# A change to a kernel

A Trainium2 kernel in Tile. Each change is traced through the code before it is run; then its result is given, and at the end why.

## The inputs

From the reference program:

~~~python
D_MODEL = 1024
BATCH = 1
SEQ = 1024
DEPTH = 1
DEC_BATCH = 8
DEC_SEQ = 16
PAST_LEN = 512
CHUNK = 64
EPS = 1e-6
SSD_HEADS = 16
SSD_HEAD_DIM = 64
D_SSM = SSD_HEADS * SSD_HEAD_DIM
SSD_GROUPS = 2
D_STATE = 128
CONV_W = 4
D_CONV = D_SSM + 2 * SSD_GROUPS * D_STATE
FOX_HEADS = 8
FOX_HEAD_DIM = 64
D_FOX = FOX_HEADS * FOX_HEAD_DIM
Q_BLOCK = 128
D_MIX = D_SSM + D_FOX
SPLIT_SIZES = (D_SSM, D_CONV, SSD_HEADS, D_FOX, D_FOX, D_FOX, FOX_HEADS)
D_IN_PROJ = sum(SPLIT_SIZES)
D_FF = 4 * D_MODEL
kernel_name = "hybrid_ssd_fox_streaming_step"
_first_inputs = setup_inputs
_narrow_inputs = setup_inputs
~~~

The reference program's inputs, by name, type and shape:

~~~text
x_prompt: float32 [1, 1024, 1024]
x_sample: float32 [8, 16, 1024]
cache_k: float32 [1, 8, 512, 8, 64]
cache_v: float32 [1, 8, 512, 8, 64]
cache_logf: float32 [1, 8, 512, 8]
state_ssm: float32 [1, 8, 16, 64, 128]
state_conv: float32 [1, 8, 3, 1536]
norm1_w: float32 [1, 1024]
w_in: float32 [1, 1024, 4120]
conv_w: float32 [1, 4, 1536]
conv_b: float32 [1, 1536]
dt_bias: float32 [1, 16]
A_log: float32 [1, 16]
D_skip: float32 [1, 16]
ssd_norm_w: float32 [1, 1024]
f_bias: float32 [1, 8]
q_norm_w: float32 [1, 64]
k_norm_w: float32 [1, 64]
w_out: float32 [1, 1536, 1024]
norm2_w: float32 [1, 1024]
w_up: float32 [1, 1024, 4096]
w_down: float32 [1, 4096, 1024]
~~~

## The kernel

This version passes the check below. Parts that the changes do not touch are left out, as marked.

~~~python
from contextlib import contextmanager
import concourse.bass as bass
import concourse.tile as tile
from concourse import mybir
F32 = mybir.dt.float32
F32R = mybir.dt.float32r
I32 = mybir.dt.int32
AF = mybir.ActivationFunctionType
ALU = mybir.AluOpType
AX = mybir.AxisListType
PSUM = bass.MemoryType.PSUM
DRAM = bass.MemoryType.DRAM
P = 128
D_MODEL = 1024
SEQ = 1024
NB = 8
TS = 16
PAST = 512
T = SEQ + NB * TS
NT = T // P
NTP = SEQ // P
TB = 384
NTB = T // TB
KD = D_MODEL // P
HS = 16
HF = 8
DF = 4096
EPS = 1e-6
NEG = -1e30
class Trunk:
    def __init__(self, nc, tc, I, O):
        self.nc, self.tc, self.I, self.O = nc, tc, I, O
        self.n = 0
    def pool(self, name, bufs=1, side="left", space=None):
        kw = dict(name=name, bufs=bufs, reuse_waits="tile")
        if space is not None:
            kw["space"] = space
        else:
            kw["side"] = side
        g = self.tc.tile_pool(**kw)
        return g
    def t(self, pool, shape, dt, tag, bufs=None):
        self.n += 1
        kw = {} if bufs is None else {"bufs": bufs}
        return pool.tile(shape, dt, tag=tag, name=f"{tag}_{self.n}", **kw)
    @contextmanager
    def later(self, by=1000000):
        self.tc.cur_priority += by
        try:
            yield
        finally:
            self.tc.cur_priority -= by
    def rsqrt(self, pool, v, out, n):
        nc = self.nc
        ti = self.t(pool, [P, n], I32, "rs_i")
# ... lines 56 to 61 left out
        for it in range(3):
            nc.vector.tensor_tensor(a, y, y, op=ALU.mult)
            nc.vector.tensor_tensor(a, a, xh, op=ALU.mult)
            nc.vector.scalar_tensor_tensor(out if it == 2 else y, a, 1.5, y, op0=ALU.add, op1=ALU.mult)
    def split(self, src, n, raw_pool, pool, tag, bufs, lo="v"):
        nc = self.nc
        raw = self.t(raw_pool, [P, n], F32, "wraw")
        nc.sync.dma_start(raw, src)
        w = self.t(pool, [P, 2, n], F32R, tag, bufs)
        nc.scalar.activation(w[:, 0, :], raw, AF.Copy)
        eng = nc.vector if lo == "v" else nc.gpsimd
        eng.tensor_tensor(w[:, 1, :], raw, w[:, 0, :].bitcast(F32), op=ALU.subtract)
        return w
    def mm(self, out, lhsT, rhs, start, stop):
        self.nc.tensor.matmul(out, lhsT, rhs, start=start, stop=stop)
    def consts(self):
        nc, I = self.nc, self.I
        p = self.cp0
# ... lines 80 to 101 left out
        nc.sync.dma_start(self.w1, I["n1w"])
    def load_x(self, tb, pr):
        nc, I = self.nc, self.I
        xh = self.t(self.xp, [P, 2, KD, TB], F32R, f"xh{tb}")
# ... lines 106 to 130 left out
        with self.later():
            self.bcast_tok(pr, r, self.r1b[:, tb * TB:(tb + 1) * TB])
    def bcast_tok(self, pool, r, out):
        nc = self.nc
        ps = self.t(self.ps, [P, 512], F32, "t")
        for j in range(3):
            dg = self.t(pool, [P, P], F32, "diag", 2)
            nc.vector.tensor_scalar(dg, self.c["ident"], r[:, j:j + 1], None, op0=ALU.mult)
            self.mm(ps[:, j * P:(j + 1) * P], self.c["ones"], dg, True, True)
        nc.scalar.activation(out, ps[:, :TB], AF.Copy)
    def qkv(self):
        nc, I, O, c = self.nc, self.I, self.O, self.c
        dp = self.dp
# ... lines 144 to 146 left out
        with self.pool("wq", 6, "right") as wp, self.pool("wqr", 3, "right") as wr, \
# ... lines 148 to 152 left out
            for g in range(4):
# ... lines 154 to 198 left out
                for i in range(NT):
# ... lines 200 to 203 left out
                    if i % 4 == 3:
                        half, i0 = i // 4, i - 3
                        for w in range(2):
# ... lines 207 to 209 left out
                            if w == 0:
# ... lines 211 to 214 left out
                                for h in range(2):
                                    for e in range(2):
                                        nc.sync.dma_start(
                                            self.Qd[g][i0:i0 + 4, 64 * e:64 * e + 64, h, :, :].rearrange("i p l t -> p i (l t)"),
                                            st[64 * h:64 * h + 64].rearrange("p i l t -> p i (l t)").bitcast(F32))
                            else:
                                st = self.t(p2, [P, 2, 512], F32R, "kst")
                                nc.scalar.activation(st[:, 0, :], ps, AF.Copy)
                                nc.vector.tensor_tensor(st[:, 1, :], ps, st[:, 0, :].bitcast(F32), op=ALU.subtract)
                                for h in range(2):
                                    for e in range(2):
                                        nc.sync.dma_start(self.KSd[g][h, 64 * e:64 * e + 64, half * 512:(half + 1) * 512],
                                                          st[64 * h:64 * h + 64, e, :].bitcast(F32))
                nc.sync.dma_start(O["kx"][:, :, sl].rearrange("i p d -> p i d"), qkv[:, :, 128:256])
                ps = self.t(self.ps, [P, 512], F32, "t")
                nc.tensor.transpose(ps[:, 0:P], qkv[:, NT - 1, 0:P], c["ident"])
                nc.tensor.transpose(ps[:, P:2 * P], qkv[:, NT - 1, P:2 * P], c["ident"])
                nc.vector.tensor_copy(self.qTs[:, g, :], ps[:, 0:P])
                nc.vector.tensor_copy(self.kTs[:, g, :], ps[:, P:2 * P])
                nc.scalar.activation(self.vs[:, g, :], qkv[:, NT - 1, 256:384], AF.Copy)
    def gates(self):
        nc, I, O, c = self.nc, self.I, self.O, self.c
        with self.pool("g1", 1) as p:
            N = NT * 24
            fl = lambda a: a.rearrange("p a b -> p (a b)")
            y = self.dtf
            nc.vector.tensor_tensor(y, y, self.bias24.unsqueeze(1).to_broadcast([P, NT, 24]), op=ALU.add)
            e = self.t(p, [P, N], F32, "e")
            z = self.t(p, [P, N], F32, "z")
            z2 = self.t(p, [P, N], F32, "z2")
            q = self.t(p, [P, N], F32, "q")
            yf = fl(y)
            nc.vector.tensor_scalar(e, yf, -1.0, None, op0=ALU.mult)
            nc.vector.tensor_tensor(e, e, yf, op=ALU.min)
            nc.scalar.activation(e, e, AF.Exp)
            nc.vector.tensor_scalar(z, e, 2.0, None, op0=ALU.add)
            nc.vector.reciprocal(z, z)
            nc.vector.tensor_tensor(z, z, e, op=ALU.mult)
            nc.vector.tensor_tensor(z2, z, z, op=ALU.mult)
            nc.vector.tensor_scalar(q, z2, 1.0 / 19, None, op0=ALU.mult)
            for m in (17, 15, 13, 11, 9, 7, 5, 3):
                nc.vector.scalar_tensor_tensor(q, q, 1.0 / m, z2, op0=ALU.add, op1=ALU.mult)
            nc.vector.tensor_scalar(z, z, 2.0, None, op0=ALU.mult)
            nc.vector.scalar_tensor_tensor(q, q, 1.0, z, op0=ALU.add, op1=ALU.mult)
            q3 = q.rearrange("p (a b) -> p a b", b=24)
            nc.vector.scalar_tensor_tensor(self.dt, y[:, :, 0:16], 0.0, q3[:, :, 0:16], op0=ALU.max, op1=ALU.add)
            nc.vector.scalar_tensor_tensor(self.lf, y[:, :, 16:24], 0.0, q3[:, :, 16:24], op0=ALU.min, op1=ALU.subtract)
            nc.gpsimd.dma_start(O["lf"], self.lf)
    def scans(self):
        nc, I, c = self.nc, self.I, self.c
        cp, dp = self.cp, self.dp
        with self.pool("sc1", 1) as p:
            al = self.t(p, [P, HS], F32, "al")
            nc.sync.dma_start(al, I["alog"].partition_broadcast(P))
            nc.scalar.activation(al, al, AF.Exp)
            dA = self.t(p, [P, NT, HS], F32, "dA")
            nc.vector.scalar_tensor_tensor(dA, self.dt, -1.0, al.unsqueeze(1).to_broadcast([P, NT, HS]),
                                           op0=ALU.mult, op1=ALU.mult)
            dAs = self.t(p, [P, NB, HS], F32, "dAs")
# ... lines 274 to 277 left out
            fl = lambda a: a.rearrange("p a b -> p (a b)")
            self.mm(ps[:, 0:128], c["tri"], fl(dA[:, 0:NTP, :]), True, True)
            self.mm(ps[:, 128:144], c["btri"], dA[:, NTP, :], True, True)
            self.mm(ps[:, 144:272], c["ones"], fl(dA[:, 0:NTP, :]), True, True)
            self.mm(ps[:, 272:288], c["bon"], dA[:, NTP, :], True, True)
            self.mm(ps[:, 288:416], c["ones"], fl(dAs), True, True)
            acs = self.acs
            tot = self.t(p, [P, 272], F32, "tot")
            nc.vector.tensor_copy(fl(acs), ps[:, 0:144])
            nc.vector.tensor_scalar(fl(self.nacs), fl(acs), -1.0, None, op0=ALU.mult)
            nc.vector.tensor_copy(tot, ps[:, 144:416])
            nc.vector.tensor_tensor(fl(self.tail), tot[:, 0:144], fl(acs), op=ALU.subtract)
            nc.vector.tensor_scalar(fl(self.tail), fl(self.tail), 0.0, None, op0=ALU.min)
            nc.scalar.activation(fl(self.tail), fl(self.tail), AF.Exp)
            nc.scalar.activation(fl(self.dec), tot[:, 0:128], AF.Exp)
            nc.scalar.activation(fl(self.decs), tot[:, 144:272], AF.Exp)
            self.acsTd = self.t(dp, [NT * HS, P], F32, "acsTd")
            pt = self.t(self.ps, [P, 512], F32, "t")
            nc.tensor.transpose(pt[:, 0:P], fl(acs)[:, 0:128], c["ident"])
# ... lines 297 to 307 left out
            ps = self.t(self.ps, [P, 512], F32, "s")
            self.mm(ps[:, 0:64], c["tri"], fl(lf[:, 0:NTP, :]), True, False)
            self.mm(ps[:, 0:64], c["ones"], fl(pre), False, True)
            self.mm(ps[:, 64:72], c["btri"], lf[:, NTP, :], True, True)
            nc.vector.tensor_copy(fl(self.cF), ps[:, 0:64])
            cn = self.t(p, [P, HF], F32, "cn")
# ... lines 314 to 319 left out
            cT = self.t(p, [P, 3 * P], F32, "cT")
            nc.vector.tensor_scalar(cT[0:64, 0:P], pt[0:64, 0:P], -1.0, None, op0=ALU.mult)
            nc.vector.tensor_copy(cT[0:HF, P:2 * P], pt[0:HF, P:2 * P])
            nc.vector.tensor_scalar(cT[0:HF, 2 * P:3 * P], pt[0:HF, P:2 * P], -1.0, None, op0=ALU.mult)
            nc.sync.dma_start(self.ncTd, cT[0:64, 0:P])
            nc.sync.dma_start(self.cnTd[0], cT[0:HF, P:2 * P])
# ... lines 326 to 332 left out
            ps = self.t(self.ps, [P, 512], F32, "s")
            self.mm(ps[:, 0:256], c["sl"], fl(lc), True, False)
            self.mm(ps[:, 0:256], c["ones"], fl(suf), False, True)
            nk = self.t(p, [P, 4, NB * HF], F32, "nk")
            nc.vector.tensor_copy(fl(nk), ps[:, 0:256])
# ... lines 338 to 343 left out
            nc.sync.dma_start(self.nckTd, nT)
    def dense_in(self, order):
        nc, I, O, c = self.nc, self.I, self.O, self.c
        dp = self.dp
        wp, wr, p = self.wp, self.wr, self.dtmp
        for cb in order:
            ws = [self.split(I["wch"][cb, :, h * 512:(h + 1) * 512], 512, wr, wp, "wc", 4, "vg"[h]) for h in range(2)]
            isz = cb < 8
            if not isz:
# ... lines 353 to 359 left out
            for tb in range(NTB):
                ps = self.t(self.ps, [P, 512], F32, "d")
                xh = self.xh[tb]
                for k in range(KD):
                    w = ws[k // 4]
                    o = (k % 4) * P
                    self.mm(ps[:, :TB], w[:, 0, o:o + P], xh[:, 0, k, :], k == 0, False)
                    self.mm(ps[:, :TB], w[:, 0, o:o + P], xh[:, 1, k, :], False, False)
                    self.mm(ps[:, :TB], w[:, 1, o:o + P], xh[:, 0, k, :], False, k == KD - 1)
                with self.later(-1010000):
                    if isz:
                        nc.vector.tensor_tensor(xr[:, tb * TB:(tb + 1) * TB], ps[:, :TB],
# ... lines 372 to 397 left out
            if isz:
                nc.sync.dma_start(self.zD[cb // 4][:, cb % 4].rearrange("c p t -> p c t"),
                                  th.rearrange("p (c t) -> p c t", t=TB))
                yield 11.7
                continue
            if b < 8:
# ... lines 404 to 406 left out
            nc.sync.dma_start(dst.rearrange("c p t -> p c t"), th.rearrange("p (c t) -> p c t", t=P))
            yield 11.7
    def fox_prompt(self):
        nc, c = self.nc, self.c
        with self.pool("fx", 2) as p:
            for g in range(4):
# ... lines 413 to 422 left out
                for i in range(NTP):
                    W = (i + 1) * P
# ... lines 425 to 430 left out
                    for h in range(2):
                        D = self.t(p, [P, SEQ], F32, "D", 4)
# ... lines 433 to 435 left out
                                                fill=NEG, base=0, channel_multiplier=1)
                        np_ = (W + 511) // 512
                        for a in range(np_):
                            lo, hi = a * 512, min(W, a * 512 + 512)
                            ps = self.t(self.ps, [P, 512], F32, "s")
                            self.mm(ps[:, :hi - lo], q[:, h, 0, :], ks[h][:, lo:hi], True, False)
                            self.mm(ps[:, :hi - lo], q[:, h, 1, :], ks[h][:, lo:hi], False, True)
                            nc.vector.tensor_tensor_reduce(D[:, lo:hi], ps[:, :hi - lo], D[:, lo:hi], 1.0, -3.4e38,
                                                           op0=ALU.add, op1=ALU.max, accum_out=sm[:, 4 * h + a:4 * h + a + 1])
                        nm = sm[:, 4 * h + 2:4 * h + 3]
                        nc.vector.tensor_reduce(nm, sm[:, 4 * h:4 * h + np_], axis=AX.X, op=ALU.max, negate=True)
                        sl = sm[:, 4 * h + 3:4 * h + 4]
                        nc.scalar.activation(D[:, :W], D[:, :W], AF.Exp, bias=nm, accum_out=sl)
                        nc.vector.reciprocal(sl, sl)
                        if h == 0:
                            nc.gpsimd.tensor_scalar(D[:, :W], D[:, :W], sl, 1.0, op0=ALU.mult, op1=ALU.mult)
                        else:
                            nc.scalar.activation(D[:, :W], D[:, :W], AF.Copy, scale=sl)
                        pt = self.t(p, [P, SEQ], F32, "pt", 3)
                        for a in range(np_):
                            lo, hi = a * 512, min(W, a * 512 + 512)
                            ps = self.t(self.ps, [P, 512], F32, "t")
                            for j in range(lo, hi, P):
                                nc.tensor.transpose(ps[:, j - lo:j - lo + P], D[:, j:j + P], c["ident"])
                            if h == 0:
                                nc.scalar.activation(pt[:, lo:hi], ps[:, :hi - lo], AF.Copy)
                            else:
                                nc.vector.tensor_copy(pt[:, lo:hi], ps[:, :hi - lo])
                        pts.append(pt)
                    o = (i % 4) * P
                    for j in range(i + 1):
                        for h in range(2):
                            self.mm(po[64 * h:64 * h + 64, o:o + P], v[:, j, 64 * h:64 * h + 64],
                                    pts[h][:, j * P:(j + 1) * P], j == 0, j == i)
                    if i % 4 == 3:
                        st = self.t(p, [P, 2, 512], F32R, "st", 1)
                        nc.scalar.activation(st[:, 0, :], po, AF.Copy)
                        nc.vector.tensor_tensor(st[:, 1, :], po, st[:, 0, :].bitcast(F32), op=ALU.subtract)
                        nc.sync.dma_start(self.mFd[g][:, :, (i - 3) * P:(i + 1) * P], st.bitcast(F32))
                    yield 0.7 * (i + 1)
    def fox_sample(self):
        nc, I, c = self.nc, self.I, self.c
        with self.pool("fs", 2) as p:
            qb = self.t(p, [P, 4, NB, 32], F32, "qb", 1)
            nc.gpsimd.memset(qb, 0.0)
            q4 = self.qTs.rearrange("p g (b t) -> p g b t", t=TS)
            nc.vector.tensor_copy(qb[0:64, :, :, 0:TS], q4[0:64])
            nc.vector.tensor_copy(qb[64:128, :, :, TS:32], q4[64:128])
            cq = self.t(p, [P, NB], F32, "cq", 1)
            nbn = self.t(p, [P, NB, TS], F32, "nbn", 1)
            mk = self.t(p, [P, TS], F32, "mk", 1)
            mk0 = self.t(p, [TS, TS], F32, "mk0", 1)
            nc.gpsimd.memset(mk0, 0.0)
            nc.gpsimd.affine_select(mk0, mk0, pattern=[[-1, TS]], compare_op=ALU.is_ge, fill=NEG, base=0, channel_multiplier=1)
            mkd = self.t(self.dp, [TS, TS], F32, "mkd")
            nc.sync.dma_start(mkd, mk0)
            for h in range(HF):
                sl = slice(h * TS, (h + 1) * TS)
                nc.sync.dma_start(cq[sl, :], self.cnTd[0, h].rearrange("(b t) -> t b", t=TS))
                nc.sync.dma_start(nbn[sl].rearrange("p b t -> p (b t)"), self.cnTd[1, h].partition_broadcast(TS))
                nc.sync.dma_start(mk[sl, :], mkd)
            psn = self.t(self.ps, [P, 512], F32, "s")
            for b in range(NB):
                for g in range(4):
                    self.mm(psn[32 * g:32 * g + 32, b * TS:(b + 1) * TS], qb[:, g, b, :],
                            self.kTs[:, g, b * TS:(b + 1) * TS], True, True)
            ln = self.t(p, [P, NB, TS], F32, "ln", 1)
            nc.vector.tensor_tensor(nbn, nbn, cq.unsqueeze(2).to_broadcast([P, NB, TS]), op=ALU.add)
            nc.vector.tensor_tensor(nbn, nbn, mk.unsqueeze(1).to_broadcast([P, NB, TS]), op=ALU.add)
            nc.vector.tensor_tensor(ln, nbn, psn[:, 0:P].rearrange("p (b t) -> p b t", t=TS), op=ALU.add)
            oS = self.t(p, [P, 4, P], F32, "oS", 1)
            for b in range(NB):
                kt = self.t(p, [P, 4, PAST], F32, "kt")
                nc.sync.dma_start(kt, I["ckT"][b])
                v = self.t(p, [P, 4, 512], F32, "cv")
                nc.sync.dma_start(v, I["cv"][b])
                D = self.t(p, [P, PAST + P], F32, "D")
                for h in range(HF):
                    nc.sync.dma_start(D[h * TS:(h + 1) * TS, 0:PAST], self.nckTd[b * HF + h].partition_broadcast(TS))
                nc.gpsimd.memset(D[:, PAST:], 0.0)
                ps = self.t(self.ps, [P, 512], F32, "s")
                for g in range(4):
                    self.mm(ps[32 * g:32 * g + 32, :], qb[:, g, b, :], kt[:, g, :], True, True)
                sm = self.t(p, [P, 8], F32, "sm")
                nc.vector.tensor_scalar(D[:, 0:PAST], D[:, 0:PAST], cq[:, b:b + 1], None, op0=ALU.add)
                nc.vector.tensor_tensor_reduce(D[:, 0:PAST], ps, D[:, 0:PAST], 1.0, -3.4e38,
                                               op0=ALU.add, op1=ALU.max, accum_out=sm[:, 0:1])
                nc.vector.tensor_reduce(sm[:, 1:2], ln[:, b, :], axis=AX.X, op=ALU.max)
                nc.vector.tensor_reduce(sm[:, 2:3], sm[:, 0:2], axis=AX.X, op=ALU.max, negate=True)
                nc.scalar.activation(D[:, 0:PAST], D[:, 0:PAST], AF.Exp, bias=sm[:, 2:3], accum_out=sm[:, 3:4])
                dn = D[:, PAST + b * TS:PAST + (b + 1) * TS]
                nc.scalar.activation(dn, ln[:, b, :], AF.Exp, bias=sm[:, 2:3], accum_out=sm[:, 4:5])
                nc.vector.tensor_tensor(sm[:, 5:6], sm[:, 3:4], sm[:, 4:5], op=ALU.add)
                nc.vector.reciprocal(sm[:, 5:6], sm[:, 5:6])
                nc.vector.tensor_scalar(D, D, sm[:, 5:6], None, op0=ALU.mult)
                pt = self.t(p, [P, 5, P], F32, "pt")
                ps = self.t(self.ps, [P, 512], F32, "t")
# ... lines 533 to 549 left out
                nc.vector.tensor_copy(oS[64:128, :, b * TS:(b + 1) * TS], p4[64:128, :, TS:32])
                yield 3.4
            st = self.t(p, [P, 2, 4, P], F32R, "st", 1)
            nc.scalar.activation(st[:, 0], oS, AF.Copy)
            nc.vector.tensor_tensor(st[:, 1], oS, st[:, 0].bitcast(F32), op=ALU.subtract)
            for g in range(4):
                nc.sync.dma_start(self.mFd[g][:, :, SEQ:T], st[:, :, g, :].bitcast(F32))
            yield 0.1
    def ssd(self, g):
        nc, I, O, c = self.nc, self.I, self.O, self.c
        p = self.sp
        acsT = self.acsTd.rearrange("(c h) t -> c h t", h=HS)
        yg = self.yg[g]
        st = None
        for ch in range(NT):
            smp = ch == NTP
# ... lines 566 to 571 left out
            M = self.t(p, [P, 8, P], F32, "M", 2)
            nc.sync.dma_start(M, acsT[ch, 8 * g:8 * g + 8, :].partition_broadcast(P))
            E = self.t(p, [P, 4, P], F32, "E", 2)
# ... lines 575 to 578 left out
            ps = self.t(self.ps, [P, 512], F32, "t")
            self.mm(ps[:, 0:P], bt, ct, True, True)
            nc.tensor.transpose(ps[:, P:2 * P], bt, c["ident"])
            cb = self.t(p, [P, P], F32, "cb", 2)
# ... lines 583 to 594 left out
            for j in range(4):
                nc.tensor.transpose(ps[:, j * P:(j + 1) * P], x[:, j, :], c["ident"])
            xd = self.t(p, [P, 8, 64], F32, "xd", 2)
            nc.vector.tensor_tensor(xd, ps.rearrange("p (h d) -> p h d", d=64),
                                    self.dt[:, ch, 8 * g:8 * g + 8].unsqueeze(2).to_broadcast([P, 8, 64]), op=ALU.mult)
            xt = self.t(p, [P, 8, 64], F32, "xt", 2)
            nc.gpsimd.tensor_tensor(xt, xd, self.tail[:, ch, 8 * g:8 * g + 8].unsqueeze(2).to_broadcast([P, 8, 64]), op=ALU.mult)
            xtf = xt.rearrange("p h d -> p (h d)")
            pd = self.t(self.ps, [P, 512], F32, "o")
            for j in range(4):
                for e in range(2):
                    h = 2 * j + e
                    self.mm(pd[64 * e:64 * e + 64, j * P:(j + 1) * P], xd[:, h, :], M[:, h, :], True, True)
            ygc = yg[:, :, ch * P:(ch + 1) * P]
            pd4 = pd.rearrange("p (a b) -> p a b", b=P)
            if ch > 0:
                po = self.t(self.ps, [P, 512], F32, "s")
                if not smp:
                    for j in range(4):
                        self.mm(po[:, j * P:(j + 1) * P], st[:, j * P:(j + 1) * P], ct, True, True)
                else:
                    for b in range(NB):
                        sb = self.t(p, [P, 512], F32, "sb", 2)
                        nc.sync.dma_start(sb, I["ssT"][b, :, g * 512:(g + 1) * 512])
                        for j in range(4):
                            o = j * P + b * TS
                            self.mm(po[:, o:o + TS], sb[:, j * P:(j + 1) * P], ct[:, b * TS:(b + 1) * TS], True, True)
                        bkb = self.t(p, [P, P], F32, "bkb", 2)
                        nc.vector.tensor_scalar(bkb, bk, c["bon"][:, b * TS:b * TS + 1], None, op0=ALU.mult)
                        pn = self.t(self.ps, [P, 512], F32, "t")
                        self.mm(pn, bkb, xtf, True, True)
                        s8 = sb.rearrange("p (h d) -> p h d", d=64)
                        nc.gpsimd.tensor_tensor(s8, s8, self.decs[:, b, 8 * g:8 * g + 8].unsqueeze(2).to_broadcast([P, 8, 64]), op=ALU.mult)
                        nc.vector.tensor_tensor(sb, pn, sb, op=ALU.add)
                        nc.sync.dma_start(O["sssm"][b, :, g * 512:(g + 1) * 512], sb)
                nc.vector.tensor_tensor(ygc, po.rearrange("p (a b) -> p a b", b=P), E, op=ALU.mult)
                nc.vector.tensor_tensor(ygc, pd4, ygc, op=ALU.add)
            else:
                nc.scalar.activation(ygc, pd4, AF.Copy)
            if not smp:
                pn = self.t(self.ps, [P, 512], F32, "t")
                self.mm(pn, bk, xtf, True, True)
                sn = self.t(p, [P, 512], F32, "st", 2)
                if ch == 0:
                    nc.vector.tensor_copy(sn, pn)
                else:
                    nc.gpsimd.tensor_tensor(sn.rearrange("p (h d) -> p h d", d=64), st.rearrange("p (h d) -> p h d", d=64),
                                            self.dec[:, ch, 8 * g:8 * g + 8].unsqueeze(2).to_broadcast([P, 8, 64]), op=ALU.mult)
                    nc.vector.tensor_tensor(sn, pn, sn, op=ALU.add)
                st = sn
                if ch == NTP - 1:
                    nc.sync.dma_start(O["pssm"][:, g * 512:(g + 1) * 512], st)
            yield 7.0 if not smp else 18.0
    def mix_fox(self):
        nc = self.nc
        mx = self.t(self.mxp, [P, 2, 4, T], F32R, "mx")
        for g in range(4):
            nc.sync.dma_start(mx[:, :, g, :].bitcast(F32), self.mFd[g])
        return mx
    def mix_ssd(self, g):
        nc = self.nc
        p = self.mtp
        mx = self.t(self.mxp, [P, 2, 4, T], F32R, "mx")
        for tb in range(NTB):
            ts = slice(tb * TB, (tb + 1) * TB)
            y = self.yg[g][:, :, ts]
            z = self.t(p, [P, 4, TB], F32, "z", 1)
            nc.sync.dma_start(z, self.zD[g][tb].rearrange("j p t -> p j t"))
            x = self.t(p, [P, 4, TB], F32, "x", 1)
            for j in range(3):
                nc.sync.dma_start(x[:, :, j * P:(j + 1) * P], self.xD[g][3 * tb + j].rearrange("b p t -> p b t"))
            for j in range(4):
                nc.vector.scalar_tensor_tensor(y[:, j, :], x[:, j, :], self.dsk[:, 4 * g + j:4 * g + j + 1], y[:, j, :],
                                               op0=ALU.mult, op1=ALU.add)
            nc.vector.tensor_tensor(y, y, z, op=ALU.mult)
            nc.scalar.activation(z, y, AF.Square)
            sq = self.t(p, [P, TB], F32, "sq", 1)
            nc.vector.tensor_reduce(sq, z.rearrange("p j t -> p t j"), axis=AX.X, op=ALU.add)
            v = self.t(p, [P, 3], F32, "v", 2)
            rv = self.t(p, [P, 3], F32, "rv", 2)
            ps = self.t(self.ps, [P, 512], F32, "t")
            for j in range(3):
                self.mm(ps[:, j:j + 1], sq[:, j * P:(j + 1) * P], self.c["ones"][:, 0:1], True, True)
            nc.vector.tensor_scalar(v, ps[:, 0:3], 1.0 / 512, EPS, op0=ALU.mult, op1=ALU.add)
            self.rsqrt(p, v, rv, 3)
            rb = self.t(p, [P, TB], F32, "rb", 2)
            self.bcast_tok(p, rv, rb)
            for j in range(4):
                s = y[:, j, :]
                nc.vector.scalar_tensor_tensor(s, s, self.snw[:, 4 * g + j:4 * g + j + 1], rb, op0=ALU.mult, op1=ALU.mult)
            nc.scalar.activation(mx[:, 0, :, ts], y, AF.Copy)
            nc.vector.tensor_tensor(mx[:, 1, :, ts], y, mx[:, 0, :, ts].bitcast(F32), op=ALU.subtract)
        return mx
    def out_part(self, part, mx, last):
        nc = self.nc
        for m in range(KD):
            w = self.split(self.I["wo"][part, :, m * 512:(m + 1) * 512], 512, self.wr3, self.wp3, "wo", 3, "g")
            for tb in range(NTB):
                ts = slice(tb * TB, (tb + 1) * TB)
                ps = self.t(self.ps, [P, 512], F32, "d")
                for k in range(4):
                    o = k * P
                    self.mm(ps[:, :TB], w[:, 0, o:o + P], mx[:, 0, k, ts], k == 0, False)
                    self.mm(ps[:, :TB], w[:, 0, o:o + P], mx[:, 1, k, ts], False, False)
                    self.mm(ps[:, :TB], w[:, 1, o:o + P], mx[:, 0, k, ts], False, k == 3)
                xx = self.x2[tb][:, m, :]
                nc.vector.tensor_tensor(xx, ps[:, :TB], xx, op=ALU.add)
                if last:
                    self.norm2_block(tb, m)
            yield 5.9
    def norm2_block(self, tb, m):
        nc = self.nc
        p = self.n2p
# ... lines 708 to 717 left out
        if m == KD - 1:
            ps = self.t(self.ps, [P, 512], F32, "t")
            for j in range(3):
                self.mm(ps[:, j:j + 1], acc[:, j * P:(j + 1) * P], self.c["ones"][:, 0:1], True, True)
            v = self.t(p, [P, 3], F32, "n2v", 2)
            rv = self.t(p, [P, 3], F32, "n2r", 2)
# ... lines 724 to 726 left out
    def mlp(self):
        nc, I, O = self.nc, self.I, self.O
        NG = DF // 512
        with self.pool("mw", 5) as wp, self.pool("mr", 3) as wr, self.pool("mh", 6) as hp, self.pool("mt", 2) as p:
            hid = {}
            def up(f):
                ws = [self.split(I["wu"][f, :, i * 512:(i + 1) * 512], 512, wr, wp, "w", 5) for i in range(2)]
                h = hid[f] = self.t(hp, [P, 2, T], F32R, "h")
                for tb in range(NTB):
                    ps = self.t(self.ps, [P, 512], F32, "d")
                    xw = self.xw[tb]
                    for k in range(KD):
                        o = (k % 4) * P
                        w = ws[k // 4]
                        self.mm(ps[:, :TB], w[:, 0, o:o + P], xw[:, 0, k, :], k == 0, False)
                        self.mm(ps[:, :TB], w[:, 0, o:o + P], xw[:, 1, k, :], False, False)
                        self.mm(ps[:, :TB], w[:, 1, o:o + P], xw[:, 0, k, :], False, k == KD - 1)
                    ts = slice(tb * TB, (tb + 1) * TB)
                    r = self.t(p, [P, TB], F32, "r")
# ... lines 746 to 748 left out
                    nc.gpsimd.tensor_tensor(h[:, 1, ts], r, h[:, 0, ts].bitcast(F32), op=ALU.subtract)
            def down(g):
                for m in range(KD):
                    w = self.split(I["wd"][g, :, m * 512:(m + 1) * 512], 512, wr, wp, "w", 5)
                    for tb in range(NTB):
                        ts = slice(tb * TB, (tb + 1) * TB)
                        ps = self.t(self.ps, [P, 512], F32, "s")
                        for k in range(4):
                            o = k * P
                            h = hid[4 * g + k]
                            self.mm(ps[:, :TB], w[:, 0, o:o + P], h[:, 0, ts], k == 0, False)
                            self.mm(ps[:, :TB], w[:, 0, o:o + P], h[:, 1, ts], False, False)
                            self.mm(ps[:, :TB], w[:, 1, o:o + P], h[:, 0, ts], False, k == 3)
                        xx = self.x2[tb][:, m, :]
                        nc.vector.tensor_tensor(xx, ps[:, :TB], xx, op=ALU.add)
# ... lines 764 to 769 left out
            for g in range(NG):
# ... lines 771 to 774 left out
                if g + 1 < NG:
                    up(4 * g + 6)
                    up(4 * g + 7)
    def weave(self, dense, chain):
        for _ in chain:
            pass
        with self.later():
            for _ in dense:
                pass
    def build(self):
        nc, tc, I, O = self.nc, self.tc, self.I, self.O
        from contextlib import ExitStack
        from itertools import chain
        with ExitStack() as es:
            self.cp0 = es.enter_context(self.pool("const0"))
            c1 = ExitStack()
            self.cp = cp = c1.enter_context(self.pool("const1"))
            self.dp = dp = es.enter_context(self.tc.tile_pool(name="dram", bufs=1, space=DRAM))
            self.ps = es.enter_context(self.pool("psum", 2, space=PSUM))
            self.consts()
            ld = lambda nm, shape, src: (lambda t: (nc.sync.dma_start(t, src), t)[1])(self.t(cp, shape, F32, nm))
            self.rstd1 = self.t(cp, [P, NT], F32, "rstd1")
            self.rstd2 = self.t(cp, [P, NT], F32, "rstd2")
            self.rg = [self.t(cp, [P, NT], F32, f"rg{g}") for g in range(2)]
            self.rgr = [self.t(cp, [P, NT], F32, f"rgr{g}") for g in range(2)]
            self.r1b = self.t(cp, [P, T], F32, "r1b")
            self.dtf = self.t(cp, [P, NT, 24], F32, "dtf")
            self.dt = self.t(cp, [P, NT, HS], F32, "dt")
            self.lf = self.t(cp, [P, NT, HF], F32, "lf")
            self.acs = self.t(cp, [P, NT, HS], F32, "acs")
            self.nacs = self.t(cp, [P, NT, HS], F32, "nacs")
            self.tail = self.t(cp, [P, NT, HS], F32, "tail")
            self.dec = self.t(cp, [P, NTP, HS], F32, "dec")
            self.decs = self.t(cp, [P, NB, HS], F32, "decs")
            self.cF = self.t(cp, [P, NTP, HF], F32, "cF")
            self.bias24 = self.t(cp, [P, 24], F32, "bias24")
            nc.sync.dma_start(self.bias24, I["bias24"].partition_broadcast(P))
            self.cwh = ld("cwh", [P, 12, 4], I["cw"])
            self.cbh = ld("cbh", [P, 12], I["cb"])
            self.cprev = ld("cprev", [P, 12, NB, 3], I["sconv"])
            self.dsk = ld("dsk", [P, 8], I["dsk"])
            self.snw = ld("snw", [P, 8], I["snw"])
            self.w2 = self.t(self.cp0, [P, KD], F32, "w2")
            nc.sync.dma_start(self.w2, I["n2w"])
            nc.vector.tensor_scalar(self.cwh, self.cwh, 0.5, None, op0=ALU.mult)
            nc.vector.tensor_scalar(self.cbh, self.cbh, 0.5, None, op0=ALU.mult)
            self.pcv = self.t(cp, [P, 12, 3], F32, "pcv")
            self.scv = self.t(cp, [P, 12, NB, 3], F32, "scv")
            self.qTs = self.t(cp, [P, 4, P], F32, "qTs")
            self.kTs = self.t(cp, [P, 4, P], F32, "kTs")
            self.vs = self.t(cp, [P, 4, P], F32, "vs")
            self.xD = [self.t(dp, [NT, 4, P, P], F32, f"xD{g}") for g in range(2)]
            self.zD = [self.t(dp, [NTB, 4, P, TB], F32, f"zD{g}") for g in range(2)]
            self.bcD = [self.t(dp, [NT, P, P], F32, f"bcD{g}") for g in range(4)]
            self.mFd = [self.t(dp, [P, 2, T], F32, f"mFd{g}") for g in range(4)]
            xs = ExitStack()
            self.xp = xs.enter_context(self.pool("xh", 1, "right"))
            self.qkv()
            self.scans()
            ws = ExitStack()
            self.wp = ws.enter_context(self.pool("wc", 5, "right"))
            self.wr = ws.enter_context(self.pool("wcr", 3, "right"))
            with self.pool("dx", 1, "right") as self.dtmp:
                fox = chain(self.fox_prompt(), self.fox_sample())
                self.weave(self.dense_in([16, 17, 18, 19] + list(range(8, 16))), fox)
            nc.sync.dma_start(O["pconv"], self.pcv)
            nc.sync.dma_start(O["sconv_o"], self.scv)
            self.yg = [None, None]
            y0 = ExitStack()
            p = y0.enter_context(self.pool("yg0", 1))
            self.yg[0] = self.t(p, [P, 4, T], F32, "yg0")
            ss = ExitStack()
            self.sp = ss.enter_context(self.pool("ssd", 2))
            with self.pool("dz", 1, "right") as self.dtmp:
                self.r1bh = self.t(self.dtmp, [P, T], F32, "r1bh")
                nc.vector.tensor_scalar(self.r1bh, self.r1b, 0.5, None, op0=ALU.mult)
                self.weave(self.dense_in(list(range(8))), self.ssd(0))
            ws.close()
            xs.close()
            x2s, y1, ws = ExitStack(), ExitStack(), ExitStack()
            x2p = x2s.enter_context(self.pool("x2", 1, "right"))
            self.x2 = []
            for tb in range(NTB):
                x2 = self.t(x2p, [P, KD, TB], F32, f"x2{tb}")
                nc.sync.dma_start(x2, I["xT"][tb])
                self.x2.append(x2)
            self.wp3 = ws.enter_context(self.pool("wo", 3, "right"))
            self.wr3 = ws.enter_context(self.pool("wor", 2, "right"))
            self.mxp = ws.enter_context(self.pool("mx", 1, "right"))
            p = y1.enter_context(self.pool("yg1", 1, "right"))
            self.yg[1] = self.t(p, [P, 4, T], F32, "yg1")
            self.mtp = y1.enter_context(self.pool("mt", 2, "right"))
            def outs():
                yield from self.out_part(0, self.mix_fox(), False)
                yield from self.out_part(1, self.mix_ssd(0), False)
            self.weave(outs(), self.ssd(1))
            ss.close()
            y0.close()
            mx = self.mix_ssd(1)
            y1.close()
            c1.close()
            with self.pool("xw", 1) as xwp:
                self.r2b = self.t(xwp, [P, T], F32, "r2b")
                self.xw = [self.t(xwp, [P, 2, KD, TB], F32R, f"xw{tb}") for tb in range(NTB)]
                with self.pool("n2", 1) as self.n2p:
                    self.n2a = [self.t(self.n2p, [P, TB], F32, f"n2a{tb}") for tb in range(NTB)]
                    for _ in self.out_part(2, mx, True):
                        pass
                ws.close()
                self.mlp()
            x2s.close()
def layout(inp):
    import numpy as np
    g = {k: np.asarray(v) for k, v in inp.items()}
    a = {}
    x = np.concatenate([g["x_prompt"].reshape(SEQ, D_MODEL), g["x_sample"].reshape(NB * TS, D_MODEL)], 0)
    a["xT"] = x.T.reshape(KD, P, NTB, TB).transpose(2, 1, 0, 3)
    w = g["w_in"][0]
    oz, oc, od, oq, ok, ov, of = 0, 1024, 2560, 2576, 3088, 3600, 4112
    gs = []
    for i in range(4):
        cols = [w[:, o + i * P:o + (i + 1) * P] for o in (oq, ok, ov)]
        if i == 0:
            cols = [w[:, od:od + 16], w[:, of:of + 8]] + cols
        m = np.concatenate(cols, 1)
        gs.append(m.reshape(KD, P, -1).transpose(1, 0, 2).reshape(P, -1))
    a["wq0"] = gs[0]
    a["wq"] = np.stack(gs[1:])
    ch = w[:, :2560].reshape(KD, P, 20, P).transpose(2, 1, 0, 3)
    a["wch"] = ch.reshape(20, P, KD * P)
    a["n1w"] = g["norm1_w"][0].reshape(KD, P).T
    a["qkw"] = np.stack([g["q_norm_w"][0], g["k_norm_w"][0]])
    a["wo"] = g["w_out"][0].reshape(3, 4, P, KD, P)[[2, 0, 1]].transpose(0, 2, 3, 1, 4).reshape(3, P, -1)
    a["wu"] = g["w_up"][0].reshape(KD, P, DF // P, P).transpose(2, 1, 0, 3).reshape(DF // P, P, -1)
    a["wd"] = g["w_down"][0].reshape(DF // 512, 4, P, KD, P).transpose(0, 2, 3, 1, 4).reshape(DF // 512, P, -1)
    a["n2w"] = g["norm2_w"][0].reshape(KD, P).T
    a["alog"] = g["A_log"][0]
    a["clf"] = g["cache_logf"][0].reshape(NB, 4, P, HF).transpose(2, 1, 0, 3).reshape(P, 4, NB * HF)
    a["ckT"] = g["cache_k"][0].reshape(NB, PAST, 4, P).transpose(0, 3, 2, 1)
    a["cv"] = g["cache_v"][0].reshape(NB, 4, P, 512).transpose(0, 2, 1, 3)
    a["ssT"] = g["state_ssm"][0].reshape(NB, 1024, P).transpose(0, 2, 1)
    a["sconv"] = g["state_conv"][0].reshape(NB, 3, 12, P).transpose(3, 2, 0, 1)
# ... lines 917 to 922 left out
OUTS = {"yT": (D_MODEL, T), "kx": (NT, P, 512), "vx": (NT, P, 512), "lf": (P, NT, HF), "pssm": (P, 1024),
        "sssm": (NB, P, 1024), "pconv": (P, 12, 3), "sconv_o": (P, 12, NB, 3)}
def kernel(**inputs):
    import numpy as np
    import concourse.bacc as _bacc
    from concourse.bass_utils import run_bass_kernel_spmd as _run
    nc = _bacc.Bacc("TRN2", target_bir_lowering=False, num_devices=1)
    arrays = layout(inputs)
    I = {k: nc.dram_tensor("in_" + k, v.shape, mybir.dt.from_np(v.dtype), kind="ExternalInput").ap()
         for k, v in arrays.items()}
    O = {k: nc.dram_tensor("out_" + k, s, F32, kind="ExternalOutput").ap() for k, s in OUTS.items()}
    with tile.TileContext(nc, schedule_with_timeline_sim=True) as tc:
        Trunk(nc, tc, I, O).build()
    res = _run(nc, [{"in_" + k: v for k, v in arrays.items()}], core_ids=[0]).results[0]
# ... lines 937 to 952 left out
~~~

## The check

Each version is built for the chip and then run in the instruction-level simulator with its race detector on. The run must end, and the outputs must be finite and agree with the reference within bounds. A version can fail by a data race, a semaphore race, a deadlock, NaN or inf, wrong values, a read of memory that it has not written, or a refusal by the build. The simulator fills memory that was never written with NaN and refuses most reads of bytes that still belong to an earlier tile. Tile gives a tile its slot at its first write; tiles of one tag take their slots in the order in which the code first writes them, while other ready work may be reordered; a deadlock over slots is found when the kernel is built.

## Change 1, to the kernel above

~~~diff
--- before.py
+++ after.py
@@ -475,7 +475,8 @@
                     yield 0.7 * (i + 1)
     def fox_sample(self):
         nc, I, c = self.nc, self.I, self.c
-        with self.pool("fs", 2) as p:
+        p = self.fsp
+        if True:
             qb = self.t(p, [P, 4, NB, 32], F32, "qb", 1)
             nc.gpsimd.memset(qb, 0.0)
             q4 = self.qTs.rearrange("p g (b t) -> p g b t", t=TS)
@@ -634,7 +635,7 @@
             if not smp:
                 pn = self.t(self.ps, [P, 512], F32, "t")
                 self.mm(pn, bk, xtf, True, True)
-                sn = self.t(p, [P, 512], F32, "st", 2)
+                sn = self.t(p, [P, 512], F32, f"st{g}", 2)
                 if ch == 0:
                     nc.vector.tensor_copy(sn, pn)
                 else:
@@ -835,23 +836,30 @@
             self.wp = ws.enter_context(self.pool("wc", 5, "right"))
             self.wr = ws.enter_context(self.pool("wcr", 3, "right"))
             with self.pool("dx", 1, "right") as self.dtmp:
-                fox = chain(self.fox_prompt(), self.fox_sample())
-                self.weave(self.dense_in([16, 17, 18, 19] + list(range(8, 16))), fox)
+                self.weave(self.dense_in([16, 17, 18, 19] + list(range(8, 16))), self.fox_prompt())
             nc.sync.dma_start(O["pconv"], self.pcv)
             nc.sync.dma_start(O["sconv_o"], self.scv)
-            self.yg = [None, None]
-            y0 = ExitStack()
-            p = y0.enter_context(self.pool("yg0", 1))
-            self.yg[0] = self.t(p, [P, 4, T], F32, "yg0")
-            ss = ExitStack()
-            self.sp = ss.enter_context(self.pool("ssd", 2))
-            with self.pool("dz", 1, "right") as self.dtmp:
+            with self.pool("dz", 1, "right") as self.dtmp, self.later():
                 self.r1bh = self.t(self.dtmp, [P, T], F32, "r1bh")
                 nc.vector.tensor_scalar(self.r1bh, self.r1b, 0.5, None, op0=ALU.mult)
-                self.weave(self.dense_in(list(range(8))), self.ssd(0))
+                for _ in self.dense_in(list(range(8))):
+                    pass
             ws.close()
             xs.close()
-            x2s, y1, ws = ExitStack(), ExitStack(), ExitStack()
+            y0, ss = ExitStack(), ExitStack()
+            p = y0.enter_context(self.pool("yg", 1))
+            self.yg = [self.t(p, [P, 4, T], F32, f"yg{g}") for g in range(2)]
+            self.sp = ss.enter_context(self.pool("ssd", 2))
+            with self.pool("fs", 2, "right") as self.fsp:
+                fs = self.fox_sample()
+                sd = [self.ssd(0), self.ssd(1)]
+                for i in range(NT):
+                    next(fs, None)
+                    for q in sd:
+                        next(q)
+                for _ in chain(fs, *sd):
+                    pass
+            x2s, ws = ExitStack(), ExitStack()
             x2p = x2s.enter_context(self.pool("x2", 1, "right"))
             self.x2 = []
             for tb in range(NTB):
@@ -861,17 +869,15 @@
             self.wp3 = ws.enter_context(self.pool("wo", 3, "right"))
             self.wr3 = ws.enter_context(self.pool("wor", 2, "right"))
             self.mxp = ws.enter_context(self.pool("mx", 1, "right"))
-            p = y1.enter_context(self.pool("yg1", 1, "right"))
-            self.yg[1] = self.t(p, [P, 4, T], F32, "yg1")
-            self.mtp = y1.enter_context(self.pool("mt", 2, "right"))
-            def outs():
-                yield from self.out_part(0, self.mix_fox(), False)
-                yield from self.out_part(1, self.mix_ssd(0), False)
-            self.weave(outs(), self.ssd(1))
+            with self.later():
+                for _ in self.out_part(0, self.mix_fox(), False):
+                    pass
             ss.close()
+            with self.pool("mt", 2) as self.mtp:
+                for _ in self.out_part(1, self.mix_ssd(0), False):
+                    pass
+                mx = self.mix_ssd(1)
             y0.close()
-            mx = self.mix_ssd(1)
-            y1.close()
             c1.close()
             with self.pool("xw", 1) as xwp:
                 self.r2b = self.t(xwp, [P, T], F32, "r2b")
~~~

### Trace

1. Hunks in order.
 - `fox_sample`: the private `with self.pool("fs", 2)` becomes `p = self.fsp`, and `if True:` keeps the indentation. Tags and shapes are unaltered.
 - `ssd`: the state tile's tag goes from `"st"` to `f"st{g}"`, two slots each.
 - First half of `build`: only `fox_prompt` is woven with the first `dense_in`. The z `dense_in` runs alone under `later()`. Then `ws` and `xs` close; pool "yg" (left) holds yg0 and yg1; "ssd" (left) and "fs" (right) open; `fox_sample`, `ssd(0)` and `ssd(1)` interleave.
 - Second half: "yg1" and the right "mt" go. `out_part(0)` runs under `later()`, `ss` closes, "mt" opens left around `out_part(1)` and both `mix_ssd` calls, then `y0` closes.

2. Names. `self.fsp` is read in a generator body, which starts at the first `next(fs, None)`, inside `with self.pool("fs", 2, "right") as self.fsp`. It is bound by then. `self.sp` and `self.yg` are likewise set before `next(q)`. `chain` is still imported and `y1` is no longer named anywhere. `self.mtp` is bound by its `with` before `mix_ssd(0)` runs.

3. Do the generators run out before their pools close?
 - `fox_sample` yields 8 times in `for b in range(NB)` and once more after `mFd`, making 9. `ssd` yields once per `ch in range(NT)`, also 9.
 - Trip i=0 runs b=0 with ch=0 of both groups. Trip i=4 runs b=4 with ch=4. Trip i=8 runs the final `st` and `mFd` writes plus the sample chunk (`smp`, ch=8) of both groups.
 - `for _ in chain(fs, *sd)` then resumes each one only to return. All code is emitted inside the "fs" block and before `ss.close()`.

4. Can the state slots block? Under one tag with two slots, ch=0 would fill both slots with the states of g=0 and g=1. At ch=1, g=0's `sn` reads the old `st` while needing a third slot, and g=1's state is not released until later code. The new tag avoids this. For g=0, `st0` has slot 0 at ch=0 and slot 1 at ch=1, reading slot 0. At ch=2 slot 0 is taken again, after the ch=1 readers (`po` matmuls and the gpsimd multiply). At ch=7 the last state goes to `O["pssm"]` and is read once more as `st` by nothing in the `smp` branch, which uses `sb`. No cycle.

5. What else lives over a yield in `ssd`? The printed tiles `M`, `E`, `cb`, `xd`, `xt`, `sb`, `bkb` are made and consumed within one trip, so two groups taking turns merely rotate the two slots. Lines 566-571, 575-578 and 583-594 are left out; the printed uses of `x`, `bt`, `ct` and `bk` are all within the chunk.

6. PSUM tags: "t", "s", "d" and "o" appear, each with two slots of [P, 512] F32, one bank apiece, so 8 banks.
 - `psn` ("s") is read into `ln` before the first yield. Each b's "s" tile is read by `tensor_tensor_reduce` in the same trip.
 - In the sample chunk, `po` ("s") and `pd` ("o") are held over the b loop while `pn` ("t") cycles: b=0, b=1, and at b=2 the first slot is needed again, released by `nc.vector.tensor_tensor(sb, pn, sb, op=ALU.add)`.
 - `po` is completed by its matmuls without any later "s" tile, and no PSUM tile spans a yield. Bank order between engines is what Tile tracks. Lines 533-549 are unseen but unchanged.

7. Could "fs" on the right form a slot cycle with the z dense work? It overlays the freed `xh`, `wc`, `wcr` and `dz` bytes, so its first writes wait for the z blocks. The printed z path takes `xh`, weights, "d" banks, `r1bh` and `zD`; nothing there is produced by `fox_sample` or `ssd`. The dependence goes one way. Sharing "s" and "t" with `ssd` makes early `ssd` chunks queue behind `fox_sample`, which is a delay only. The priority offset does not change data edges, and a base-priority tile over late-priority bytes simply becomes ready later.

8. Pool nesting.
 - Left: const0, const1, yg, ssd; then ssd off, mt on and off, yg off, const1 off, xw on.
 - Right: xh, wc, wcr, dx and dz off in turn, `ws.close()`, `xs.close()`; then fs on and off; then x2, wo, wor, mx. `ws.close()` removes mx, wor, wo before `x2s.close()`. All last-in first-out.

9. Space.
 - In `out_part(0)` the right holds x2 36,864 + wo 12,288 + wor 4,096 + mx 36,864 = 90,112 bytes per partition. Formerly yg1 (18,432) and mt were there too. The left gains 18,432 for yg1 and 4,096 for the second state tag, while mt is absent there. The total in `out_part(0)` falls.
 - During fs, x2 and `xh` (73,728) are both absent; kt and cv take 16,384 each, and the rest is small. This is not a squeeze. With mt left, ssd is gone.

10. Is `mx` safe with one slot? Order of first writes: `mix_fox` (late), `mix_ssd(0)` (base), `mix_ssd(1)` (base). The raised base priority might suggest `mix_ssd(0)` overtaking, but tiles of one tag are first written in code order, and the slot is freed only after `out_part(0)`'s matmuls. The same order holds "wo", "wraw" and "d". While `mix_ssd(0)` waits at its `mx` write, it may hold `yg[0]` and mt tiles; `out_part(0)` needs none of them. `mix_ssd(1)` waits for `out_part(1)`, whose code precedes it. No loop closes.

11. Moved reads. `zD` is written by the z blocks before `mix_ssd` reads it, and `xD` by the first dense pass before `ssd`. `mFd[:, :, SEQ:T]` is written at trip i=8, before `mix_fox` reads it. `self.qTs`, `cnTd`, `nckTd`, `dt`, `tail`, `dec`, `decs` come from earlier `qkv` and `scans`, and their const1 or DRAM tiles live until `c1.close()` or later. `yg[1]` is written for every chunk 0..8 before `mix_ssd(1)`. `dsk` and `snw` are read before `c1.close()`. The x2 accumulation over parts 0, 1, 2 keeps its code order as read-modify-write dependences.

12. Values and operands. No arithmetic, shape or engine changes. All four new pool-side choices are SBUF to SBUF, and GpSimd still reads only SBUF (`s8`, `st`, `xd`). The Trainium skill's page on PSUM says GpSimd and DMA cannot touch PSUM; no touched line makes them do so.

13. Weighing. No printed line gives a fault. The riskiest new access is the carried state under interleaving, closed by `sn = self.t(p, [P, 512], F32, f"st{g}", 2)`. Next is the late-priority `mx`, closed by code order on its tag. What remains uncertain is the left-out text of `ssd` and `dense_in`, and slot pressure among mixed priorities. The forecast is that the version passes.

Verdict before the run: it passes the check (chance of passing: 83 in 100).

### Result

The version passed the check.

## Why change 1 passed

A near version deadlocked:

~~~text
DeadlockException: Deadlock detected!
Tile sb_1273_7695 (needed by I-7696, InstDMACopy from kernel.py::619) is waiting for a slot of tag 'sb' of pool 'ssd' (bufs=2); all of that tag's slots are held by sb_1267_7669, sb_1270_7682.
Tile wraw_1618_9776 (needed by I-9777, InstDMACopy from kernel.py::69) is waiting for a slot of tag 'wraw' of pool 'mr' (bufs=3); all of that tag's slots are held by wraw_1605_9670, wraw_1607_9675, wraw_1616_9771.
Tile st_991_6415 (needed by I-6416, InstTensorTensor from kernel.py::642) is waiting for a slot of tag 'st' of pool 'ssd' (bufs=2); all of that tag's slots are held by st_951_6235, st_965_6289.
[cut]
~~~

From that version to this one:

~~~diff
--- before.py
+++ after.py
@@ -636,5 +636,5 @@
                 pn = self.t(self.ps, [P, 512], F32, "t")
                 self.mm(pn, bk, xtf, True, True)
-                sn = self.t(p, [P, 512], F32, "st", 2)
+                sn = self.t(p, [P, 512], F32, f"st{g}", 2)
                 if ch == 0:
                     nc.vector.tensor_copy(sn, pn)
~~~

The place most likely to break was the carried state `sn`. The change steps `ssd(0)` and `ssd(1)` in turn, so both states are alive together.

From the code: `st` from chunk ch-1 is still read by the instruction that first writes the new `sn`, namely `nc.gpsimd.tensor_tensor(sn..., st..., self.dec...)`. Each group therefore needs two slots at once. The deciding rule, from the stated check: a tile takes its slot at its first write, and one tag's first writes follow code order.

With `"st", 2` shared, ch=0 fills both slots, one per group. At ch=1 group 0 needs a third. Its own old state is freed only by that blocked instruction, and group 1's by later code. `f"st{g}"` gives each group two slots.

The near version differs only in that tag, and its message names it: `st_991_6415`, wanted by an `InstTensorTensor`, waits while `st_951_6235` and `st_965_6289` hold both slots. That these are the two groups' ch=0 states is likely; the message does not say so. The `sb` and `wraw` waits are likely consequences. The kernel before the change used one `"st"` tag safely because `ssd(0)` ran to its end before `ssd(1)` began. Tile finds this deadlock while building, so nothing reaches a chip.

The trace in hindsight. Step 4 decided it, and its account of the shared tag matches the near version's message. The byte figures of step 9 recount correctly, as do the nine yields of step 3.

Three false steps. Step 6, "no PSUM tile spans a yield": true of the printed `ssd` and `fox_sample` lines, but in `fox_prompt` `po` is filled over four trips and read only in the fourth, at `i % 4 == 3`, so it spans three yields; that generator does not take turns with `ssd` or `fox_sample`. Step 12, "All four new pool-side choices": three sides change, for yg1, "fs" and "mt". Step 7, "It overlays the freed `xh`, `wc`, `wcr` and `dz` bytes": `xh` was the first pool on the right and takes 73,728 bytes, while the printed "fs" tiles come to 54,496, so "fs" likely overlays `xh` alone; the wait for the z blocks, which read `xh`, stands.

Steps 5 and 6 rested partly on left-out lines, as they said. The pass settles, for the checker, the doubts about mixed priorities, the `mx` slot and pool space.

To carry over. When two generators that each carry a tile from step to step are changed from running one after the other to taking turns, count the live tiles per tag: under a shared tag, where the instruction that first writes a new state still reads the old one, the current state of every generator and at least one new state must fit the slots together.
